# A change to a kernel

A Trainium2 kernel in Tile. Each change is traced through the code before it is run; then its result is given, and at the end why.

## The inputs

From the reference program:

~~~python
D_MODEL = 1024
BATCH = 1
SEQ = 512
DEPTH = 2
CHUNK = 64
Q_BLOCK = 128
EPS = 1e-6
ROPE_THETA = 10000.0
SB_HEAD_DIM = 64
SB_WIDTH = D_MODEL // 2
SB_HEADS = SB_WIDTH // SB_HEAD_DIM
DF_HEAD_DIM = 64
DF_WIDTH = D_MODEL - SB_WIDTH
DF_HEADS = DF_WIDTH // (2 * DF_HEAD_DIM)
MIX_WIDTH = SB_WIDTH + DF_WIDTH
PROJ_WIDTH = 3 * SB_WIDTH + 3 * DF_WIDTH
D_FF = 4 * D_MODEL
kernel_name = "hybrid_stickbreak_diffattn_sqrelu"
_drawn_inputs = setup_inputs
def setup_inputs(seed: int = 0) -> dict:
    key = jax.random.key(seed)
    ks = jax.random.split(key, 14)
    f32 = jnp.float32
    out_scale = (2.0 * DEPTH) ** -0.5
    x = jax.random.normal(ks[0], (BATCH, SEQ, D_MODEL), f32)
    w_in = jax.random.normal(ks[1], (DEPTH, D_MODEL, PROJ_WIDTH), f32) * D_MODEL ** -0.5
    w_o = jax.random.normal(ks[2], (DEPTH, MIX_WIDTH, D_MODEL), f32) * (MIX_WIDTH ** -0.5) * out_scale
    attn_norm = 1.0 + 0.02 * jax.random.normal(ks[3], (DEPTH, D_MODEL), f32)
    subln_norm = 1.0 + 0.02 * jax.random.normal(ks[4], (DEPTH, 2 * DF_HEAD_DIM), f32)
    lam_q1 = 0.1 * jax.random.normal(ks[5], (DEPTH, DF_HEAD_DIM), f32)
    lam_k1 = 0.1 * jax.random.normal(ks[6], (DEPTH, DF_HEAD_DIM), f32)
    lam_q2 = 0.1 * jax.random.normal(ks[7], (DEPTH, DF_HEAD_DIM), f32)
    lam_k2 = 0.1 * jax.random.normal(ks[8], (DEPTH, DF_HEAD_DIM), f32)
    mlp_norm = 1.0 + 0.02 * jax.random.normal(ks[9], (DEPTH, D_MODEL), f32)
    w_ff1 = jax.random.normal(ks[10], (DEPTH, D_MODEL, D_FF), f32) * D_MODEL ** -0.5
    w_ff2 = jax.random.normal(ks[11], (DEPTH, D_FF, D_MODEL), f32) * (D_FF ** -0.5) * out_scale
    final_norm = 1.0 + 0.02 * jax.random.normal(ks[12], (D_MODEL,), f32)
    return {"x": x, "w_in": w_in, "w_o": w_o, "attn_norm": attn_norm,
            "subln_norm": subln_norm, "lam_q1": lam_q1, "lam_k1": lam_k1,
            "lam_q2": lam_q2, "lam_k2": lam_k2, "mlp_norm": mlp_norm,
            "w_ff1": w_ff1, "w_ff2": w_ff2, "final_norm": final_norm}
def setup_inputs(seed=0):
    import zlib
    import numpy as np
    out = dict(_drawn_inputs(seed))
    spreads = {}
    factors = {'attn_norm': 4.3, 'subln_norm': 8.0, 'mlp_norm': 3.566, 'final_norm': 2.888}
    for name, (base, spread) in spreads.items():
        noise = np.random.default_rng([zlib.crc32(name.encode()), seed]).standard_normal(out[name].shape)
        drawn = base * np.exp(spread * noise) if base else spread * noise
        out[name] = __import__('jax').numpy.asarray(drawn.astype(out[name].dtype))
    for name, factor in factors.items():
        out[name] = (out[name] * factor).astype(out[name].dtype)
    return out
~~~

## The kernel

This version passes the check below. Parts that the changes do not touch are left out, as marked.

~~~python
import math
from contextlib import ExitStack
import concourse.bass as bass
import concourse.tile as tile
from concourse import mybir
from concourse.masks import make_identity
from concourse._compat import with_exitstack
F32 = mybir.dt.float32
F32R = mybir.dt.float32r
BF16 = mybir.dt.bfloat16
AF = mybir.ActivationFunctionType
ALU = mybir.AluOpType
AX = mybir.AxisListType
PSUM = bass.MemoryType.PSUM
P = 128
S = 512
D = 1024
L = 2
FF = 4096
KC = D // P
FC = FF // P
HC = FC // 2
# ... lines 23 to 30 stand in the diff
    units = []
    def qk(l, cq, ck, b):
        units.append(("p", l, cq + b * P))
        units.append(("p", l, ck + b * P))
    def vv(l, cb):
        for eh in range(2):
            for j in range(2):
                units.append(("v", l, cb + eh * 256, j))
    for l in range(L):
        for item in ORDER:
            if item[0] == "v":
                vv(l, DFV if item[1] == "d" else SBV)
            elif item[0] == "d":
                qk(l, DFQ, DFK, int(item[1]))
            else:
                qk(l, SBQ, SBK, int(item[1]))
        for half in (1, 0):
            for j in range(4):
                units.append(("o", l, half, j))
        for half in range(2):
            for f in range(HC):
                units.append(("1", l, half * HC + f))
# ... lines 53 to 90 stand in the diff
        i = self.used
        assert _UNITS[i][0] == kind
        self.used += 1
        self.do_split(i + 2)
        return self.tiles.pop(i)
@with_exitstack
def trunk(ctx, tc, xT, w, gains, lamv, cos, sin, out):
    nc = tc.nc
    cp = ctx.enter_context(tc.tile_pool(name="cp", bufs=1))
    wraw = ctx.enter_context(tc.tile_pool(name="wraw", bufs=3))
    wspl = ctx.enter_context(tc.tile_pool(name="wspl", bufs=2))
    ps = ctx.enter_context(tc.tile_pool(name="ps", bufs=2, space=PSUM))
    def bank(tag, name, bufs=2):
        return ps.tile([P, 512], F32, tag=tag, name=name, bufs=bufs)
    W = _Weights(nc, w, wraw, wspl)
# ... lines 106 to 115 stand in the diff
    nc.vector.memset(ones, 1.0)
    mhalf = cp.tile([P, 4], F32, tag="mhalf", name="mhalf")
    nc.vector.memset(mhalf, -0.5)
    edge = cp.tile([P, S], F32, tag="edge", name="edge")
    nc.gpsimd.memset(edge[:, 0:384], 0.0)
    nc.vector.tensor_copy(edge[:, 384:512], ident)
    ind = cp.tile([1, P], BF16, tag="ind", name="ind")
    nc.vector.memset(ind[:, 0:64], 1.0)
    nc.vector.memset(ind[:, 64:128], 0.0)
    neg = cp.tile([1, 64], BF16, tag="neg", name="neg")
# ... lines 126 to 155 stand in the diff
    sq = cp.tile([P, S], F32, tag="sq", name="sq")
    rcol = cp.tile([P, 4], F32, tag="rcol", name="rcol")
    rbc = cp.tile([P, S], F32, tag="rbc", name="rbc")
    ms = cp.tile([P, 4], F32, tag="ms", name="ms")
    chi = cp.tile([P, 4], F32R, tag="chi", name="chi")
    clo = cp.tile([P, 4], F32, tag="clo", name="clo")
    dg_hi = cp.tile([P, S], F32R, tag="dgh", name="dg_hi")
    dg_lo = cp.tile([P, S], F32R, tag="dgl", name="dg_lo")
    ones_r = cp.tile([P, P], F32R, tag="onesr", name="ones_r")
    nc.vector.memset(ones_r.bitcast(F32), 1.0)
    def split(hi, lo, src):
        nc.scalar.activation(hi, src, AF.Copy)
        nc.vector.tensor_tensor(out=lo, in0=src, in1=hi.bitcast(F32), op=ALU.subtract)
    def make_h(c, g):
        nc.scalar.activation(h_hi[:, c, :], x[:, c, :], AF.Copy, scale=g)
# ... lines 171 to 182 stand in the diff
            nc.tensor.matmul(pt[:, j : j + 1], src[:, j * P : (j + 1) * P], ones, start=True, stop=True)
        nc.vector.tensor_scalar(out=ms, in0=pt[:, 0:4], scalar1=inv_n, scalar2=EPS, op0=ALU.mult, op1=ALU.add)
        nc.gpsimd.tensor_tensor(out=col, in0=ms, in1=mhalf, op=ALU.pow)
        nc.vector.tensor_copy(chi, col)
        nc.vector.tensor_sub(clo, col, chi.bitcast(F32))
        idb = ident.unsqueeze(1).to_broadcast([P, 4, P])
        eng.tensor_mul(
            dg_hi.rearrange("p (j t) -> p j t", j=4), idb, chi.bitcast(F32).unsqueeze(2).to_broadcast([P, 4, P]))
        eng.tensor_mul(
            dg_lo.rearrange("p (j t) -> p j t", j=4), idb, clo.unsqueeze(2).to_broadcast([P, 4, P]))
    def rms_b(bc, name):
        pb = bank("t", "rb_" + name)
        nc.tensor.matmul(pb, ones_r, dg_hi, start=True, stop=False)
        nc.tensor.matmul(pb, ones_r, dg_lo, start=False, stop=True)
        nc.scalar.copy(bc, pb)
    def three(pt, a, b, first, last):
        ah, al = a
        bh, bl = b
        nc.tensor.matmul(pt, ah, bh, start=first, stop=False)
        nc.tensor.matmul(pt, ah, bl, start=False, stop=False)
        nc.tensor.matmul(pt, al, bh, start=False, stop=last)
    def hpair(c):
        return h_hi[:, c, :], h_lo[:, c, :]
    def wpair(u, c, n=P):
        return u[0][:, c * n : (c + 1) * n], u[1][:, c * n : (c + 1) * n]
    def block(name):
        pt = bank("mm", name, 3)
        u = W.next("p" if name[0] == "p" else "1")
        for c in range(KC):
# ... lines 212 to 217 stand in the diff
            a2 = actx.enter_context(tc.tile_pool(name=f"a2{l}", bufs=2))
            md_hi = ap_.tile([P, 4, S], F32R, tag="mdh", name=f"mdh{l}")
            md_lo = ap_.tile([P, 4, S], F32R, tag="mdl", name=f"mdl{l}")
            vs = ap_.tile([P, 4, 8, P], F32R, tag="vs", name=f"vs{l}")
            vd_hi = ap_.tile([P, 4, 512], F32R, tag="vdh", name=f"vdh{l}")
            vd_lo = ap_.tile([P, 4, 512], F32R, tag="vdl", name=f"vdl{l}")
            ms_hi, ms_lo = vd_hi, vd_lo
            zt = []
            for i in range(2):
                zh = ap_.tile([P, 512], F32R, tag=f"zh{i}", name=f"zh{l}_{i}")
                zl = ap_.tile([P, 512], F32R, tag=f"zl{i}", name=f"zl{l}_{i}")
                nc.gpsimd.memset(zh[:, 0:128].bitcast(F32), 0.0)
                nc.gpsimd.memset(zl[:, 0:128].bitcast(F32), 0.0)
                zt.append((zh, zl))
# ... lines 232 to 244 stand in the diff
                            c = 4 * j + cc
                            for tb in range(4):
                                hh = h_hi[:, c, tb * P : (tb + 1) * P]
                                hl = h_lo[:, c, tb * P : (tb + 1) * P]
# ... lines 249 to 282 stand in the diff
                    nc.scalar.activation(qa[0:64, :], t[0:64, :], AF.Copy, scale=SCALE)
                    nc.scalar.activation(qb[64:128, :], t[64:128, :], AF.Copy, scale=SCALE)
                    for lo, hi, src in ((qa[64:128, :], qa[0:64, :], t[0:64, :]),
                                        (qb[0:64, :], qb[64:128, :], t[64:128, :])):
                        nc.vector.scalar_tensor_tensor(
                            out=lo, in0=src, scalar=SCALE, in1=hi.bitcast(F32), op0=ALU.mult, op1=ALU.subtract)
                    return qa, qb
                ka = a2.tile([P, S], F32R, tag="ka", name="ka" + nm)
                kb = a2.tile([P, S], F32R, tag="kb", name="kb" + nm)
                kl = a2.tile([P, S], F32R, tag="kl", name="kl" + nm)
                nc.scalar.activation(ka[0:64, :], t[0:64, :], AF.Copy)
                nc.scalar.activation(kb[64:128, :], t[64:128, :], AF.Copy)
                for r0, hi in ((0, ka), (64, kb)):
                    nc.vector.tensor_tensor(
                        out=kl[r0 : r0 + 64, :], in0=t[r0 : r0 + 64, :], in1=hi[r0 : r0 + 64, :].bitcast(F32),
                        op=ALU.subtract)
                nc.scalar.activation(ka[64:128, :], t[0:64, :], AF.Copy)
                nc.scalar.activation(kb[0:64, :], t[64:128, :], AF.Copy)
                return ka, kb, kl
            def scores(pt, st, m, i, mask):
                wd = P * (i + 1)
                wp = max(wd, 256)
                q = st["q"][m]
                k = st["k"][m]
                kl = st["k"][2]
                rows = slice(64 * m, 64 * m + 64)
                qs = slice(i * P, (i + 1) * P)
                nc.tensor.matmul(pt[:, 0:wp], q[:, qs], k[:, 0:wp], start=True, stop=False)
                if mask:
                    nc.tensor.matmul(pt[:, wd - 64 : wd], ind, neg, start=False, stop=False)
# ... lines 313 to 327 stand in the diff
                    nc.gpsimd.memset(C[:, wd : wd + 1], 0.0)
                    nc.vector.tensor_tensor_scan(
                        out=C[:, 0:wd][:, ::-1], data0=keep[:, 0:wd][:, ::-1], data1=edge[:, S - wd : S][:, ::-1],
                        initial=0.0, op0=ALU.mult, op1=ALU.add)
                    nc.gpsimd.tensor_mul(sig[:, 0:wd], sig[:, 0:wd], C[:, 1 : wd + 1])
                    u["w"].append(sig)
# ... lines 334 to 340 stand in the diff
                    nm = f"{l}d{b}{i}"
                    sm = a2.tile([P, 6], F32, tag="sm", name="sm" + nm, bufs=4)
                    pr = []
# ... lines 344 to 350 stand in the diff
                            p[:, 0:wd], pt[:, 0:wd], AF.Exp, bias=sm[:, m : m + 1], accum_out=sm[:, 2 + m : 3 + m])
                        pr.append(p)
                    nc.vector.reciprocal(sm[:, 4:6], sm[:, 2:4])
                    nc.vector.tensor_mul(sm[:, 5:6], sm[:, 5:6], nlam[:, l : l + 1])
                    nc.gpsimd.tensor_mul(pr[0][:, 0:wd], pr[0][:, 0:wd], sm[:, 4:5].to_broadcast([P, wd]))
                    nc.vector.scalar_tensor_tensor(
                        out=pr[0][:, 0:wd], in0=pr[1][:, 0:wd], scalar=sm[:, 5:6], in1=pr[0][:, 0:wd],
                        op0=ALU.mult, op1=ALU.add)
                    u["w"].append(pr[0])
                    yield max(wd, 256) * 4 * MMC
            def s2(u):
                half = u["half"]
                nm = f"{l}{u['kind']}{u['b']}{u['m']}{half}"
                u["wT"] = {}
                for bk in range(half + 1):
                    zed = bk == half
                    pt = bank("t", f"T{nm}{bk}")
                    for kk in (1, 0):
                        kb = 2 * bk + kk
                        for qi in range(2):
                            if kb > 2 * half + qi:
                                continue
                            off = (1 - kk) * 256 + qi * P
                            nc.tensor.transpose(pt[:, off : off + P], u["w"][qi][:, kb * P : (kb + 1) * P], ident)
                    if zed:
                        zh, zl = zt[zn[0] % 2]
                        zn[0] += 1
                        a = 128
                    else:
                        zh = a2.tile([P, 512], F32R, tag="fh", name="fh" + nm, bufs=1)
                        zl = a2.tile([P, 512], F32R, tag="fl", name="fl" + nm, bufs=1)
                        a = 0
                    split(zh[:, a:512], zl[:, a:512], pt[:, a:512])
                    for kk in range(2):
                        u["wT"][2 * bk + kk] = (
                            zh[:, (1 - kk) * 256 : (2 - kk) * 256], zl[:, (1 - kk) * 256 : (2 - kk) * 256])
                yield (7 if half else 3) * 0.11
            heads = {}
            def s3(u):
                half, b, m, kind = u["half"], u["b"], u["m"], u["kind"]
                key = (kind, b, m)
                if half == 0:
                    heads[key] = bank("o", f"O{l}{kind}{b}{m}", 1)
                o = heads[key][:, half * 256 : half * 256 + 256]
                n = 2 * half + 2
                for kb in range(n):
                    wh, wl = u["wT"][kb]
                    if kind == "s":
                        v = vs[:, kb, 2 * b + m, :]
                        nc.tensor.matmul(o, v, wh, start=(kb == 0), stop=False)
                        nc.tensor.matmul(o, v, wl, start=False, stop=(kb == n - 1))
                    else:
                        three(o, (vd_hi[:, kb, b * P : (b + 1) * P], vd_lo[:, kb, b * P : (b + 1) * P]), (wh, wl),
                              kb == 0, kb == n - 1)
                if half == 1:
                    o = heads.pop(key)
                    if kind == "s":
                        if m == 0:
                            heads[("mt", b)] = a2.tile([P, S], F32, tag="mt", name=f"mt{l}{b}")
                        mt = heads[("mt", b)]
                        oc = a2.tile([64, S], F32, tag="oc", name=f"oc{l}{b}{m}")
                        nc.scalar.copy(oc, o[64:128, :])
                        nc.vector.tensor_add(mt[64 * m : 64 * m + 64, :], o[0:64, :], oc)
                        if m == 1:
                            split(ms_hi[:, b, :], ms_lo[:, b, :], mt)
                    else:
                        os_ = a2.tile([P, S], F32, tag="mt", name=f"os{l}{b}")
                        sqo = a2.tile([P, S], F32, tag="oc", name=f"sqo{l}{b}")
                        nc.scalar.activation(sqo, o, AF.Square)
                        nc.scalar.copy(os_, o)
                        rc = a2.tile([P, 4], F32, tag="rc", name=f"rc{l}{b}")
                        yield n * 256 * 3 * MMC
                        rms_a(sqo, 1.0 / P, rc, f"d{l}{b}", nc.gpsimd)
                        late.append((b, os_))
                        yield 0.3
                        return
                yield n * 256 * (2 if kind == "s" else 3) * MMC
            units = []
            for b in range(4):
                for half in range(2):
                    units.append({"kind": "d", "b": b, "m": 0, "half": half})
            for b in range(4):
# ... lines 433 to 439 stand in the diff
                rb = a2.tile([P, S], F32, tag="oc", name=f"rb{l}{b}")
                rms_b(rb, f"d{l}{b}")
                nc.vector.scalar_tensor_tensor(
                    out=os_, in0=os_, scalar=gsub[:, l : l + 1], in1=rb, op0=ALU.mult, op1=ALU.mult)
                split(md_hi[:, b, :], md_lo[:, b, :], os_)
# ... lines 445 to 473 stand in the diff
                    for dd in range(2):
                        db = 2 * j + dd
                        pt = bank("mm", f"wo{l}{half}{db}", 3)
                        for e in range(4):
                            a = u[0][:, e * 256 + dd * P : e * 256 + dd * P + P]
                            b_ = u[1][:, e * 256 + dd * P : e * 256 + dd * P + P]
                            mh, ml = (md_hi, md_lo) if half else (ms_hi, ms_lo)
                            three(pt, (a, b_), (mh[:, e, :], ml[:, e, :]), e == 0, e == 3)
                            if e == 1:
                                yield 6 * 0.216
                        nc.vector.tensor_add(x[:, db, :], x[:, db, :], pt)
                        if half == 0:
                            make_h(db, gcol("mlp", l, db))
                            add_sq(db, db == 0)
                        yield 6 * 0.216
            def dense():
# ... lines 490 to 496 stand in the diff
            at = attn()
            done = spent = 0.0
# ... lines 499 to 504 stand in the diff
                        live = False
                    elif c == 0:
                        break
# ... lines 508 to 513 stand in the diff
            for _ in wo(0):
                pass
        with ExitStack() as fctx:
            fp = fctx.enter_context(tc.tile_pool(name=f"ff{l}", bufs=20))
            f2 = fctx.enter_context(tc.tile_pool(name=f"f2{l}", bufs=2))
            last = l == L - 1
            def evict_u(pt, half, f, us):
                t = f2.tile([P, S], F32, tag="t", name=f"ft{l}{half}{f}")
                uu = f2.tile([P, S], F32, tag="u", name=f"fu{l}{half}{f}")
                hi = fp.tile([P, S], F32R, tag="uh", name=f"uh{l}{half}{f}")
                lo = fp.tile([P, S], F32R, tag="ul", name=f"ul{l}{half}{f}")
                nc.vector.scalar_tensor_tensor(out=t, in0=pt, scalar=0.0, in1=rbc, op0=ALU.max, op1=ALU.mult)
                nc.scalar.activation(uu, t, AF.Square)
                split(hi, lo, uu)
                us.append((hi, lo))
            for half in range(2):
                us = []
                for f in range(HC):
                    step = 0
                    for pt in block(f"f{l}_{half}_{f}"):
                        if half == 0 and (f, step) == (0, 3):
                            rms_a(ssq, 1.0 / D, rcol, f"m{l}", nc.vector)
                        if half == 0 and (f, step) == (1, 1):
                            rms_b(rbc, f"m{l}")
                        step += 1
                    if half == 0 and f == 0:
                        first = pt
# ... lines 541 to 569 stand in the diff
            blk = w_in[l, 512 * u[3] : 512 * u[3] + 512, u[2] : u[2] + 256]
        elif kind == "p":
# ... lines 572 to 584 stand in the diff
    gains = np.concatenate([an.reshape(L * KC, P), mn.reshape(L * KC, P), fn.reshape(KC, P), sn], 0)
    lam = np.stack([np.asarray(inputs[k]) for k in ("lam_q1", "lam_k1", "lam_q2", "lam_k2")], 1)
    inv = (1.0 / (np.float32(10000.0) ** (np.arange(0, 64, 2, dtype=np.float32) / np.float32(64)))).astype(np.float32)
    ang = (np.arange(S, dtype=np.float32)[None, :] * inv[:, None]).astype(np.float64)
    cs, sn_ = np.cos(ang).astype(np.float32), np.sin(ang).astype(np.float32)
    return {
        "xT": xT,
        "w": wu,
        "gains": np.ascontiguousarray(gains.T),
        "lamv": np.ascontiguousarray(lam.reshape(-1)),
        "cos": np.concatenate([cs] * 4, 0),
        "sin": np.concatenate([-sn_, sn_] * 2, 0),
    }
def kernel(**inputs):
# ... lines 599 to 606 left out
    for name, a in laid.items():
        arrays[f"in_{name}"] = a
        args.append(nc.dram_tensor(f"in_{name}", a.shape, _mybir.dt.from_np(a.dtype), kind="ExternalInput").ap())
    args.append(nc.dram_tensor("out_xT", (KC, P, S), F32, kind="ExternalOutput").ap())
# ... lines 611 to 615 left out
~~~

## The check

Each version is built for the chip and then run in the instruction-level simulator with its race detector on. The run must end, and the outputs must be finite and agree with the reference within bounds. A version can fail by a data race, a semaphore race, a deadlock, NaN or inf, wrong values, a read of memory that it has not written, or a refusal by the build. The simulator fills memory that was never written with NaN and refuses most reads of bytes that still belong to an earlier tile. Tile gives a tile its slot at its first write; tiles of one tag take their slots in the order in which the code first writes them, while other ready work may be reordered; a deadlock over slots is found when the kernel is built.

## Change 1, to the kernel above

~~~diff
--- before.py
+++ after.py
@@ -23,8 +23,11 @@
 EPS = 1e-6
 SCALE = 0.125
 NEG = -1.0e30
+END = 2
 MMC = 0.000422
 ORDER = ("vd", "d0", "d1", "d2", "vs", "d3", "s0", "s1", "s2", "s3")
+LAG2, LAG3, KSB = 2, 3, 7
+DLY_R, DLY_D, DLY_S = 3.5, 3.0, 3.5
 LEAD, TAIL, ATT, DENSE = 20.0, 2.0, 54.0, 145.0
 SBQ, SBK, SBV, DFQ, DFK, DFV = (i * 512 for i in range(6))
 def _unit_list():
@@ -53,38 +56,51 @@
             for db in range(KC):
                 for s in range(2):
                     units.append(("2", l, half, db, s))
+            if (l, half) == (L - 1, 1):
+                for f in range(FC - END, FC):
+                    units.append(("e", l, f))
     return units
 _UNITS = _unit_list()
+def _ff2_rows(u):
+    n = HC - END if (u[1], u[2]) == (L - 1, 1) else HC
+    a = u[2] * HC + u[4] * (n // 2)
+    return a, a + n // 2
 class _Weights:
     def __init__(self, nc, dram, rawp, splp):
         self.nc, self.dram, self.rawp, self.splp = nc, dram, rawp, splp
         self.loaded = self.split = self.used = 0
         self.raw, self.tiles = {}, {}
         self.depth = 3
+    def parts(self, i):
+        u = _UNITS[i]
+        if u[0] == "2":
+            a, b = _ff2_rows(u)
+            return [(0, (b - a) * P)]
+        return [(0, 1024)]
     def load(self, n):
         while self.loaded < min(n, len(_UNITS)):
             i = self.loaded
             t = self.rawp.tile([P, 1024], F32, tag="raw", name=f"raw{i}")
-            if i < 2:
-                self.nc.sync.dma_start(t[:, 0:512], self.dram[i][:, 0:512])
-                self.nc.sync.dma_start(t[:, 512:1024], self.dram[i][:, 512:1024])
-            else:
-                self.nc.sync.dma_start(t, self.dram[i])
+            for a, b in self.parts(i):
+                self.nc.sync.dma_start(t[:, a:b], self.dram[i][:, a:b])
             self.raw[i] = t
             self.loaded += 1
+    def split_part(self, i, a, b):
+        nc = self.nc
+        if i not in self.tiles:
+            hi = self.splp.tile([P, 1024], F32R, tag="whi", name=f"whi{i}")
+            lo = self.splp.tile([P, 1024], F32R, tag="wlo", name=f"wlo{i}")
+            self.tiles[i] = (hi, lo)
+        hi, lo = self.tiles[i]
+        raw = self.raw[i]
+        nc.scalar.activation(hi[:, a:b], raw[:, a:b], AF.Copy)
+        nc.vector.tensor_tensor(out=lo[:, a:b], in0=raw[:, a:b], in1=hi[:, a:b].bitcast(F32), op=ALU.subtract)
     def do_split(self, n):
-        nc = self.nc
         while self.split < min(n, len(_UNITS)):
             i = self.split
             self.load(i + 1)
-            hi = self.splp.tile([P, 1024], F32R, tag="whi", name=f"whi{i}")
-            lo = self.splp.tile([P, 1024], F32R, tag="wlo", name=f"wlo{i}")
-            raw = self.raw.pop(i)
-            parts = ((0, 512), (512, 1024)) if i < 2 else ((0, 1024),)
-            for a, b in parts:
-                nc.scalar.activation(hi[:, a:b], raw[:, a:b], AF.Copy)
-                nc.vector.tensor_tensor(out=lo[:, a:b], in0=raw[:, a:b], in1=hi[:, a:b].bitcast(F32), op=ALU.subtract)
-            self.tiles[i] = (hi, lo)
+            for a, b in self.parts(i):
+                self.split_part(i, a, b)
             self.split += 1
             self.load(i + self.depth)
     def next(self, kind):
@@ -106,10 +122,13 @@
     x = cp.tile([P, KC, S], F32, tag="x", name="x")
     g_all = cp.tile([P, 42], F32, tag="g", name="g_all")
     nc.scalar.dma_start(g_all, gains)
-    nc.scalar.dma_start(x[:, 0, :], xT[0])
-    W.load(1)
-    for c in range(1, KC):
-        nc.scalar.dma_start(x[:, c, :], xT[c])
+    raws = [wraw.tile([P, 1024], F32, tag="raw", name=f"raw{i}") for i in range(2)]
+    for c in range(KC):
+        i, a = c // 4, (c % 4) * 256
+        nc.sync.dma_start(x[:, c, :], xT[c])
+        nc.sync.dma_start(raws[i][:, a : a + 256], w[i][:, a : a + 256])
+    W.raw = dict(enumerate(raws))
+    W.loaded = 2
     ident = cp.tile([P, P], F32, tag="ident", name="ident")
     make_identity(nc, ident)
     ones = cp.tile([P, 1], F32, tag="ones", name="ones")
@@ -126,30 +145,11 @@
     nc.vector.memset(neg, NEG)
     cos_t = cp.tile([P, S], F32, tag="cos", name="cos_t")
     sin_t = cp.tile([P, S], F32, tag="sin", name="sin_t")
-    nc.gpsimd.dma_start(cos_t, cos)
-    nc.gpsimd.dma_start(sin_t, sin)
     def gcol(which, l, c):
         i = {"attn": l * 8, "mlp": 16 + l * 8, "final": 32, "sub": 40 + l}[which] + c
         return g_all[:, i : i + 1]
     nlam = cp.tile([P, L], F32, tag="nlam", name="nlam")
     gsub = cp.tile([P, L], F32, tag="gsub", name="gsub")
-    with tc.tile_pool(name="lamp", bufs=1) as lp:
-        lam_in = lp.tile([P, L * 4 * 64], F32, tag="lamin", name="lam_in")
-        nc.gpsimd.dma_start(lam_in, lamv.partition_broadcast(P))
-        lam4 = lam_in.rearrange("p (l j d) -> p l j d", l=L, j=4)
-        lam_pr = lp.tile([P, L, 2, 64], F32, tag="lampr", name="lam_pr")
-        lam_sm = lp.tile([P, L, 2], F32, tag="lamsm", name="lam_sm")
-        lam_ex = lp.tile([P, L, 2], F32, tag="lamex", name="lam_ex")
-        for l in range(L):
-            for m in range(2):
-                nc.vector.tensor_mul(lam_pr[:, l, m, :], lam4[:, l, 2 * m, :], lam4[:, l, 2 * m + 1, :])
-                nc.vector.tensor_reduce(out=lam_sm[:, l, m : m + 1], in_=lam_pr[:, l, m, :], axis=AX.X, op=ALU.add)
-        nc.scalar.activation(lam_ex.rearrange("p l m -> p (l m)"), lam_sm.rearrange("p l m -> p (l m)"), AF.Exp)
-        for l in range(L):
-            li = 0.8 - 0.6 * math.exp(-0.3 * l)
-            nc.vector.tensor_sub(nlam[:, l : l + 1], lam_ex[:, l, 1:2], lam_ex[:, l, 0:1])
-            nc.vector.tensor_scalar_add(nlam[:, l : l + 1], nlam[:, l : l + 1], -li)
-            nc.vector.tensor_scalar_mul(gsub[:, l : l + 1], gcol("sub", l, 0), 1.0 - li)
     h_hi = cp.tile([P, KC, S], F32R, tag="h_hi", name="h_hi")
     h_lo = cp.tile([P, KC, S], F32R, tag="h_lo", name="h_lo")
     ssq = cp.tile([P, S], F32, tag="ssq", name="ssq")
@@ -171,12 +171,12 @@
         nc.vector.scalar_tensor_tensor(
             out=h_lo[:, c, :], in0=x[:, c, :], scalar=g, in1=h_hi[:, c, :].bitcast(F32),
             op0=ALU.mult, op1=ALU.subtract)
-    def add_sq(c, first):
+    def add_sq(c, first, eng=nc.gpsimd):
         if first:
             nc.scalar.activation(ssq, x[:, c, :], AF.Square)
         else:
             nc.scalar.activation(sq, x[:, c, :], AF.Square)
-            nc.gpsimd.tensor_tensor(out=ssq, in0=ssq, in1=sq, op=ALU.add)
+            eng.tensor_tensor(out=ssq, in0=ssq, in1=sq, op=ALU.add)
     def rms_a(src, inv_n, col, name, eng):
         pt = bank("t", "rs_" + name)
         for j in range(4):
@@ -212,6 +212,61 @@
             three(pt, wpair(u, c), hpair(c), c == 0, c == KC - 1)
             if c % 2 == 1:
                 yield pt if c == KC - 1 else None
+    def constants(a2):
+        nc.sync.dma_start(cos_t, cos)
+        nc.sync.dma_start(sin_t, sin)
+        lam_in = a2.tile([P, L * 4 * 64], F32, tag="t", name="lam_in")
+        nc.sync.dma_start(lam_in, lamv.partition_broadcast(P))
+        lam4 = lam_in.rearrange("p (l j d) -> p l j d", l=L, j=4)
+        lam_pr = a2.tile([P, L, 2, 128], F32, tag="t", name="lam_pr")[:, :, :, 0:64]
+        lam_sm = cp.tile([P, L, 2], F32, tag="lamsm", name="lam_sm")
+        lam_ex = cp.tile([P, L, 2], F32, tag="lamex", name="lam_ex")
+        for l in range(L):
+            for m in range(2):
+                nc.vector.tensor_mul(lam_pr[:, l, m, :], lam4[:, l, 2 * m, :], lam4[:, l, 2 * m + 1, :])
+                nc.vector.tensor_reduce(out=lam_sm[:, l, m : m + 1], in_=lam_pr[:, l, m, :], axis=AX.X, op=ALU.add)
+        nc.scalar.activation(lam_ex.rearrange("p l m -> p (l m)"), lam_sm.rearrange("p l m -> p (l m)"), AF.Exp)
+        for l in range(L):
+            li = 0.8 - 0.6 * math.exp(-0.3 * l)
+            nc.vector.tensor_sub(nlam[:, l : l + 1], lam_ex[:, l, 1:2], lam_ex[:, l, 0:1])
+            nc.vector.tensor_scalar_add(nlam[:, l : l + 1], nlam[:, l : l + 1], -li)
+            nc.vector.tensor_scalar_mul(gsub[:, l : l + 1], gcol("sub", l, 0), 1.0 - li)
+    def finale(us, pool):
+        ws = [W.next("e") for _ in range(END)]
+        for t in range(2):
+            tk = slice(256 * t, 256 * t + 256)
+            for db in range(KC):
+                pt = bank("mm", f"fe{t}{db}", 3)[:, 0:256]
+                for f in range(END):
+                    three(pt, wpair(ws[f], db), [r[:, tk] for r in us[f]], f == 0, f == END - 1)
+                nc.vector.tensor_add(x[:, db, tk], x[:, db, tk], pt)
+                if db == 0:
+                    nc.scalar.activation(ssq[:, tk], x[:, db, tk], AF.Square)
+                else:
+                    nc.scalar.activation(sq[:, tk], x[:, db, tk], AF.Square)
+                    nc.vector.tensor_add(ssq[:, tk], ssq[:, tk], sq[:, tk])
+                nc.scalar.activation(x[:, db, tk], x[:, db, tk], AF.Copy, scale=gcol("final", 0, db))
+        for t in range(2):
+            tk = slice(256 * t, 256 * t + 256)
+            pt = bank("t", f"rs_f{t}")
+            for j in range(2):
+                sl = slice(256 * t + j * P, 256 * t + j * P + P)
+                nc.tensor.matmul(pt[:, j : j + 1], ssq[:, sl], ones, start=True, stop=True)
+            m = pool.tile([P, 2], F32, tag="fm", name=f"fm{t}")
+            r = pool.tile([P, 2], F32, tag="fr", name=f"fr{t}")
+            nc.vector.tensor_scalar(out=m, in0=pt[:, 0:2], scalar1=1.0 / D, scalar2=EPS, op0=ALU.mult, op1=ALU.add)
+            nc.gpsimd.tensor_tensor(out=r, in0=m, in1=mhalf[:, 0:2], op=ALU.pow)
+            pb = bank("s", f"rb_f{t}")
+            for j in range(2):
+                nc.tensor.matmul(
+                    pb[:, j * P : (j + 1) * P], r[:, j : j + 1].to_broadcast([P, P]), ident, start=True, stop=True)
+            nc.scalar.copy(rbc[:, tk], pb[:, 0:256])
+            for c in range(0, KC, 2):
+                y = pool.tile([P, 2, 256], F32, tag="y", name=f"y{t}{c}", bufs=4)
+                for k in range(2):
+                    eng = nc.gpsimd if (c, k) in ((0, 1), (4, 0), (6, 1)) else nc.vector
+                    eng.tensor_mul(y[:, k, :], x[:, c + k, tk], rbc[:, tk])
+                nc.sync.dma_start(out[c : c + 2, :, tk].rearrange("c p t -> p c t"), y)
     for l in range(L):
         with ExitStack() as actx:
             ap_ = actx.enter_context(tc.tile_pool(name=f"at{l}", bufs=1))
@@ -232,13 +287,29 @@
             zn = [0]
             if l == 0:
                 for c in range(KC):
+                    W.split_part(c // 4, (c % 4) * 256, (c % 4) * 256 + 256)
                     make_h(c, gcol("attn", 0, c))
-                    add_sq(c, c == 0)
-                    if c == 0:
-                        W.do_split(1)
+                W.split = 2
+                W.load(3)
+                for c in range(KC):
+                    add_sq(c, c == 0, nc.vector)
+                constants(a2)
+            def vevict(kind, eh, pv):
+                for tb in range(4):
+                    r = rcol[:, tb : tb + 1]
+                    src = pv[tb // 2][:, (tb % 2) * 256 : (tb % 2) * 256 + 256]
+                    if kind == "d":
+                        hi, lo = (t[:, tb, eh * 256 : eh * 256 + 256] for t in (vd_hi, vd_lo))
+                    else:
+                        hi, lo = (vs[:, tb, eh * 4 : eh * 4 + 4, a : a + 64] for a in (0, 64))
+                        src = src.rearrange("p (h e) -> p h e", h=4)
+                    nc.scalar.activation(hi, src, AF.Copy, scale=r)
+                    nc.vector.scalar_tensor_tensor(
+                        out=lo, in0=src, scalar=r, in1=hi.bitcast(F32), op0=ALU.mult, op1=ALU.subtract)
             def vproj(kind, norm):
                 for eh in range(2):
-                    pv = [bank("mm", f"pv{l}{kind}{eh}{i}", 3) for i in range(2)]
+                    tags = (("mm", 3), ("s", 2) if norm and eh else ("mm", 3))
+                    pv = [bank(t, f"pv{l}{kind}{eh}{i}", n) for i, (t, n) in enumerate(tags)]
                     for j in range(2):
                         u = W.next("v")
                         for cc in range(4):
@@ -249,34 +320,40 @@
                                 o = pv[tb // 2][:, (tb % 2) * 256 : (tb % 2) * 256 + 256]
                                 three(o, (hh, hl), wpair(u, cc, 256), c == 0 and tb % 2 == 0, c == KC - 1 and tb % 2 == 1)
                             yield 12 * 0.108
-                        if norm and eh == 0 and j == 1:
-                            rms_a(ssq, 1.0 / D, rcol, f"a{l}", nc.vector)
-                    if norm and eh == 1:
+                            if norm and eh == 1 and c == 2:
+                                rms_a(ssq, 1.0 / D, rcol, f"a{l}", nc.vector)
+                                vevict(kind, 0, old)
+                    if norm and eh == 0:
+                        old = pv
+                        continue
+                    if norm:
                         rms_b(rbc, f"a{l}")
-                    for tb in range(4):
-                        r = rcol[:, tb : tb + 1]
-                        src = pv[tb // 2][:, (tb % 2) * 256 : (tb % 2) * 256 + 256]
-                        if kind == "d":
-                            hi, lo = (t[:, tb, eh * 256 : eh * 256 + 256] for t in (vd_hi, vd_lo))
-                        else:
-                            hi, lo = (vs[:, tb, eh * 4 : eh * 4 + 4, a : a + 64] for a in (0, 64))
-                            src = src.rearrange("p (h e) -> p h e", h=4)
-                        nc.scalar.activation(hi, src, AF.Copy, scale=r)
-                        nc.vector.scalar_tensor_tensor(
-                            out=lo, in0=src, scalar=r, in1=hi.bitcast(F32), op0=ALU.mult, op1=ALU.subtract)
+                    vevict(kind, eh, pv)
             stacks = {}
             def evict_qk(pt, kind, b, which):
                 nm = f"{l}{kind}{b}{which}"
-                t = a2.tile([P, S], F32, tag="t", name="t" + nm)
+                t = a2.tile([P, S], F32, tag="t", name="t" + nm, bufs=3)
                 nc.vector.tensor_mul(t, pt, rbc)
-                if kind == "d":
-                    sw = a2.tile([P, S], F32, tag="sw", name="sw" + nm, bufs=1)
-                    for a in (0, 64):
-                        nc.sync.dma_start(sw[a : a + 32, :], t[a + 32 : a + 64, :])
-                        nc.sync.dma_start(sw[a + 32 : a + 64, :], t[a : a + 32, :])
-                    nc.gpsimd.tensor_mul(t, t, cos_t)
+                if kind == "s":
+                    stacks[(kind, b, which)] = stack(t, nm, which)
+                    if which == "k":
+                        ready[(kind, b)] = clock[0] + DLY_S
+                    return
+                sw = a2.tile([P, S], F32, tag="sw", name="sw" + nm)
+                tc_ = a2.tile([P, S], F32, tag="t", name="c" + nm, bufs=3)
+                for a in (0, 64):
+                    nc.sync.dma_start(sw[a : a + 32, :], t[a + 32 : a + 64, :])
+                    nc.sync.dma_start(sw[a + 32 : a + 64, :], t[a : a + 32, :])
+                nc.gpsimd.tensor_mul(tc_, t, cos_t)
+                def rest():
                     nc.gpsimd.tensor_mul(sw, sw, sin_t)
-                    nc.vector.tensor_add(t, t, sw)
+                    nc.vector.tensor_add(tc_, tc_, sw)
+                    stacks[(kind, b, which)] = stack(tc_, nm, which)
+                    if which == "k":
+                        ready[(kind, b)] = clock[0] + DLY_D
+                later.append((clock[0] + DLY_R, rest))
+            later = []
+            def stack(t, nm, which):
                 if which == "q":
                     qa = a2.tile([P, S], F32R, tag="qa", name="qa" + nm)
                     qb = a2.tile([P, S], F32R, tag="qb", name="qb" + nm)
@@ -313,15 +390,15 @@
                 nc.tensor.matmul(pt[:, 0:wp], q[rows, qs], kl[rows, 0:wp], start=False, stop=True)
             def s1_sb(u):
                 b, m, half = u["b"], u["m"], u["half"]
-                st = stacks[("s", b)]
+                st = {w: stacks[("s", b, w)] for w in "qk"}
                 u["w"] = []
                 for i in (2 * half, 2 * half + 1):
                     wd = P * (i + 1)
                     nm = f"{l}s{b}{m}{i}"
                     pt = bank("s", "S" + nm)
                     scores(pt, st, m, i, False)
-                    keep = a2.tile([P, S], F32, tag="ks", name="keep" + nm, bufs=5)
-                    sig = a2.tile([P, S], F32, tag="ks", name="sig" + nm, bufs=5)
+                    keep = a2.tile([P, S], F32, tag="ks", name="keep" + nm, bufs=KSB)
+                    sig = a2.tile([P, S], F32, tag="ks", name="sig" + nm, bufs=KSB)
                     C = a2.tile([P, S + 1], F32, tag="C", name="C" + nm)
                     nc.scalar.activation(keep[:, 0:wd], pt[:, 0:wd], AF.Sigmoid, scale=-1.0)
                     nc.scalar.activation(sig[:, 0:wd], pt[:, 0:wd], AF.Sigmoid)
@@ -334,7 +411,7 @@
                     yield max(wd, 256) * 2 * MMC
             def s1_df(u):
                 b, half = u["b"], u["half"]
-                st = stacks[("d", b)]
+                st = {w: stacks[("d", b, w)] for w in "qk"}
                 u["w"] = []
                 for i in (2 * half, 2 * half + 1):
                     wd = P * (i + 1)
@@ -344,7 +421,7 @@
                     for m in range(2):
                         pt = bank("s", f"S{nm}{m}")
                         scores(pt, st, m, i, True)
-                        p = a2.tile([P, S], F32, tag="ks", name=f"p{nm}{m}", bufs=5)
+                        p = a2.tile([P, S], F32, tag="ks", name=f"p{nm}{m}", bufs=KSB)
                         nc.vector.tensor_reduce(
                             out=sm[:, m : m + 1], in_=pt[:, 0:wd], axis=AX.X, op=ALU.max, negate=True)
                         nc.scalar.activation(
@@ -433,7 +510,10 @@
                 for m in range(2):
                     for half in range(2):
                         units.append({"kind": "s", "b": b, "m": m, "half": half})
-            ready = set()
+            ready = {}
+            clock = [0.0]
+            def ok(key):
+                return ready.get(key, 1e9) <= clock[0]
             late = []
             def finish():
                 b, os_ = late.pop(0)
@@ -445,29 +525,26 @@
                 return 0.43
             def attn():
                 n = len(units)
-                for i in range(n + 2):
+                for i in range(n + LAG3):
                     fin = bool(late)
                     if i < n:
                         u = units[i]
-                        while (u["kind"], u["b"]) not in ready:
+                        while not ok((u["kind"], u["b"])):
                             yield 0
                         yield from (s1_sb if u["kind"] == "s" else s1_df)(u)
-                    if 0 <= i - 1 < n:
-                        yield from s2(units[i - 1])
+                    if 0 <= i - LAG2 < n:
+                        yield from s2(units[i - LAG2])
                     if fin:
                         yield finish()
-                    if 0 <= i - 2 < n:
-                        while "v" + units[i - 2]["kind"] not in ready:
+                    if 0 <= i - LAG3 < n:
+                        while not ok("v" + units[i - LAG3]["kind"]):
                             yield 0
-                        yield from s3(units[i - 2])
+                        yield from s3(units[i - LAG3])
             def qk(kind, b):
-                st = {}
                 for which in ("q", "k"):
                     for pt in block(f"p{l}{kind}{b}{which}"):
                         yield 6 * 0.216
-                    st[which] = evict_qk(pt, kind, b, which)
-                stacks[(kind, b)] = st
-                ready.add((kind, b))
+                    evict_qk(pt, kind, b, which)
             def wo(half):
                 for j in range(4):
                     u = W.next("o")
@@ -490,7 +567,7 @@
                 for item in ORDER:
                     if item[0] == "v":
                         yield from vproj(item[1], item[1] == "d")
-                        ready.add(item)
+                        ready[item] = clock[0] + 1.5
                     else:
                         yield from qk(item[0], int(item[1]))
                 yield from wo(1)
@@ -499,6 +576,9 @@
             live = True
             for cost in dense():
                 done += cost
+                clock[0] = done + spent
+                while later and later[0][0] <= clock[0]:
+                    later.pop(0)[1]()
                 while live and done - LEAD > 0 and spent < ATT * (done - LEAD) / (DENSE - LEAD - TAIL):
                     c = next(at, None)
                     if c is None:
@@ -508,6 +588,7 @@
                     else:
                         spent += c
             left = 0.0
+            clock[0] = 1e8
             for c in at:
                 left += c
             print("attn", l, "dense", done, "spent", spent, "left", left)
@@ -541,29 +622,25 @@
                         continue
                     for pt, f in ([(first, 0), (pt, 1)] if (half, f) == (0, 1) else [(pt, f)]):
                         evict_u(pt, half, f, us)
+                fin = last and half == 1
+                n = HC - END if fin else HC
                 for db in range(KC):
                     pt = bank("mm", f"f2_{l}{half}{db}", 3)
                     for s in range(2):
                         u = W.next("2")
-                        for f in range(8):
-                            three(pt, wpair(u, f), us[s * 8 + f], s == 0 and f == 0, s == 1 and f == 7)
+                        for f in range(n // 2):
+                            g = s * (n // 2) + f
+                            three(pt, wpair(u, f), us[g], g == 0, g == n - 1)
                     nc.vector.tensor_add(x[:, db, :], x[:, db, :], pt)
-                    if half == 1:
-                        if not last:
-                            make_h(db, gcol("attn", l + 1, db))
+                    if half == 1 and not last:
+                        make_h(db, gcol("attn", l + 1, db))
                         add_sq(db, db == 0)
-            if last:
-                rms_a(ssq, 1.0 / D, rcol, "fin", nc.vector)
-                rms_b(rbc, "fin")
-                for c in range(KC):
-                    y = f2.tile([P, S], F32, tag="y", name=f"y{c}", bufs=4)
-                    nc.vector.scalar_tensor_tensor(
-                        out=y, in0=x[:, c, :], scalar=gcol("final", 0, c), in1=rbc, op0=ALU.mult, op1=ALU.mult)
-                    nc.sync.dma_start(out[c], y)
+                if fin:
+                    finale(us[n:], f2)
 def _layout(inputs):
     import numpy as np
     w_in, w_o, w1, w2 = (np.asarray(inputs[k]) for k in ("w_in", "w_o", "w_ff1", "w_ff2"))
-    wu = np.empty((len(_UNITS), P, 1024), np.float32)
+    wu = np.zeros((len(_UNITS), P, 1024), np.float32)
     for i, u in enumerate(_UNITS):
         kind, l = u[0], u[1]
         if kind == "v":
@@ -572,13 +649,16 @@
             blk = w_in[l, :, u[2] : u[2] + P]
         elif kind == "o":
             blk = w_o[l, 512 * u[2] : 512 * u[2] + 512, 256 * u[3] : 256 * u[3] + 256]
+        elif kind == "e":
+            blk = w2[l, u[2] * P : u[2] * P + P]
         elif kind == "1":
             blk = w1[l, :, P * u[2] : P * u[2] + P]
         else:
-            r = (u[2] * HC + u[4] * 8) * P
-            blk = w2[l, r : r + 1024, P * u[3] : P * u[3] + P]
+            a, b = _ff2_rows(u)
+            blk = w2[l, a * P : b * P, P * u[3] : P * u[3] + P]
         n = blk.shape[1]
-        wu[i] = blk.reshape(-1, P, n).transpose(1, 0, 2).reshape(P, 1024)
+        m = blk.size // P
+        wu[i, :, :m] = blk.reshape(-1, P, n).transpose(1, 0, 2).reshape(P, m)
     x = np.asarray(inputs["x"])
     xT = np.ascontiguousarray(x.reshape(S, KC, P).transpose(1, 2, 0))
     an, mn, fn, sn = (np.asarray(inputs[k]) for k in ("attn_norm", "mlp_norm", "final_norm", "subln_norm"))
~~~

### Trace

1. The hunks in order:
   - Constants: END=2, LAG2=2, LAG3=3, KSB=7 and three delays.
   - Units: two "e" units are added. `_ff2_rows`, `parts` and `split_part` handle narrower units.
   - Start: x and the raw0/raw1 pieces are loaded on sync, interleaved.
   - The `lamp` pool and the cos/sin loads leave the prologue and return as `constants(a2)`.
   - `add_sq` gains an engine argument.
   - `finale` is new. It uses banks mm, t and s, and pool tags fm, fr and y.
   - `vproj` defers its first eviction. One accumulator moves to tag s.
   - `evict_qk` defers its rope tail. Tag t goes from 2 to 3 slots, sw from 1 to 2.
   - Tag ks goes from 5 to 7 slots. `ready` and `clock` become timed.
   - The attention lags grow. FF2 leaves two blocks to `finale`, and `_layout` follows.

2. Weight units. For (l, half) = (1, 1), n = 14, so `a = 16 + s*7`: rows 16..22, then 23..29. The load covers 7*128 = 896 columns, and `wpair(u, f)` runs f = 0..6 and ends at 896. The "e" units carry blocks 30 and 31, and `us[14:]` holds exactly those activations. An "e" block is [128, 1024], so `wpair(ws[f], db)` gives rows of the block against output columns db. Nothing unwritten is read.

3. Split slots. The first `W.next("e")` runs `do_split(N)`, so units N-2 and N-1 fill both `whi` slots, and N-3 has been used. At the start, `split_part` fills units 0 and 1 in 256-column parts, each from a loaded quarter. `W.split = 2` then makes the first `do_split(2)` empty. `W.load(3)` takes the third raw slot. These counts hold.

4. Constants. `lam_in` is 512 floats, 2048 B. `lam_pr` is [2, 2, 128], also 2048 B, sliced to 64. nlam and gsub are written before any attention emission, and cos_t and sin_t before the first `evict_qk`. Tag t is first requested with the pool's two buffers and later with `bufs=3`; the printed lines do not show how a mixed count is taken.

5. V projection. In the norm case eh 0 holds two mm banks; eh 1 takes the third mm bank and one s bank. Could the held banks block anything? At c == 2, `rms_a` uses tag t and `vevict(kind, 0, old)` frees the pair before the next mm request. Attention has not started, since `done` must pass LEAD. Banks total 3+2+2+1 = 8.

6. Deferred rope. A q eviction at T queues `rest` for T+3.5. Block k yields 1.296 four times, so `rest` runs at the third yield (3.9), before the k eviction. Tiles of t go tq, tcq, tk, tck, and each reused slot's last reader is already emitted. `later` is FIFO, so k's readiness implies that the q stack exists.

7. Lags. During s1(i), units i-1 and i-2 hold two ks tiles each. Unit i peaks at one held plus two live: 4+3 = 7 = KSB. The last d unit (7) reaches s3 at i = 10 and `finish` at i = 11, both inside s0's four units. Readiness of s0 comes near done = 95, while `wo(1)` starts near 124, so md is written first. The zh/zl and fh/fl relation between s2 and s3 keeps its distance of one unit.

8. Finale arithmetic. ssq is squared before x is scaled by the final gain, separately per token half. `r.to_broadcast` against ident gives r[n] on every partition. The GpSimd operands are all SBUF. The output is x * g * rms in the right layout.

9. Space. The attention phase grows by t 2048, sw 2048 and ks 4096, with two small tiles in cp. The total, in bytes per partition with 32-byte padding:
   - cp: x, h_hi and h_lo 49152. Edge, cos, sin, ssq, sq, rbc, dgh and dgl 16384. Small tiles: g 192, ident 512, ones_r 512, ind 256, neg 128 and ten of 32, together 1920. Sum 67456.
   - wraw 3*4096 = 12288; wspl 4*4096 = 16384. Running sum 96128.
   - at: mdh, mdl, vdh and vdl 32768; vs 4*8*128*4 = 16384; four z tiles 8192. Sum 57344, running 153472.
   - a2: t 6144, sw 4096, qa/qb/ka/kb/kl 20480, ks 14336, C 2*2080 = 4160, sm 128, fh and fl 4096, mt 4096, oc 4096, rc 64. Sum 61696.

   Total 215168.

10. The Trainium skill's SBUF page gives 224 KiB less 16 KiB of DMA-descriptor scratch, about 208 KiB usable: 212992. The total exceeds it by 2176 bytes. Could tag t count only two slots, from its first request? Then 213120 remains, still 128 over. Does the end of the `lamp` pool help? It was closed before attention and never part of this peak. The same sum for the earlier version gives 215168 - 8192 - 64 = 206912, which fits, so the method agrees with the passing code.

11. Could the scratch be absent, since no `gpsimd.dma_start` remains in printed lines? The page states the carveout as a fixed reserve. The lines of `kernel` that create the core object are left out. All pools of the peak (cp, wraw, wspl, at, a2) are open together, so no overlap of lifetimes lowers it.

12. The FF phase: 96128 + 81920 + t and u 8192 + y 8192 + fm and fr 128 = 194560, which fits.

13. Weighing: the schedules, slots and arithmetic of the change close. The attention peak of 215168 bytes does not fit 212992, on every schedule, and this is met at build, before any run. The remaining doubt is the exact size of the reserve. The forecast is a refusal for lack of SBUF space.

Verdict before the run: the build refuses it (chance of passing: 36 in 100).

### Result

The version was refused by the build.

~~~text
AssertionError: In a pool, same tags must have the same bufs, align_bytes and offset, but bufs 3 != 2 or align_bytes 32 != 32 or offset None != None for t
  line 577, in trunk: for cost in dense():
  line 572, in dense: yield from qk(item[0], int(item[1]))
  line 547, in qk: evict_qk(pt, kind, b, which)
  line 335, in evict_qk: t = a2.tile([P, S], F32, tag="t", name="t" + nm, bufs=3)
~~~

## Trying a fix

The message names tag t with "bufs 3 != 2"; alignment and offset agree. In layer 0, `constants(a2)` makes `lam_in` and `lam_pr` under tag t without a count, so the tag takes the two buffers of pool a2. After the V projection, `evict_qk` for the first q asks for t with `bufs=3`, the line that the message stops at. The change moved the two lambda tiles into this tag and raised the count in `evict_qk` only. Step 4 saw the mixed count and left it open. Every request must give one count. Three is what the deferred rope asks for, so the two lambda tiles should name it. The other tags of a2, f2 and the banks in the printed lines give one count each.

~~~diff
--- before.py
+++ after.py
@@ -216,8 +216,8 @@
         nc.sync.dma_start(cos_t, cos)
         nc.sync.dma_start(sin_t, sin)
-        lam_in = a2.tile([P, L * 4 * 64], F32, tag="t", name="lam_in")
+        lam_in = a2.tile([P, L * 4 * 64], F32, tag="t", name="lam_in", bufs=3)
         nc.sync.dma_start(lam_in, lamv.partition_broadcast(P))
         lam4 = lam_in.rearrange("p (l j d) -> p l j d", l=L, j=4)
-        lam_pr = a2.tile([P, L, 2, 128], F32, tag="t", name="lam_pr")[:, :, :, 0:64]
+        lam_pr = a2.tile([P, L, 2, 128], F32, tag="t", name="lam_pr", bufs=3)[:, :, :, 0:64]
         lam_sm = cp.tile([P, L, 2], F32, tag="lamsm", name="lam_sm")
         lam_ex = cp.tile([P, L, 2], F32, tag="lamex", name="lam_ex")
~~~

All four requests for tag t then say three, so this assertion cannot fire again. The patch adds no bytes to the trace's count, which already took three slots: 215168. The main risk is that this sum passes 212992 if the 16 KiB reserve applies, a fault that the assertion would have hidden. The lambda tiles are last read before the rope tiles need their slots. The space doubt keeps the chance near even. Chance of passing: 50 in 100.

The patched version was refused by the build.

~~~text
ValueError: Not enough space for pool "a20" with 60.25 kb per partition, max_allocated=0 in MemoryType.SB. There was 57.96875 kb per partition left
  Pool allocated at kernel.py:273
  line 692, in kernel: trunk(tc, *args)
~~~

### A second try, on top of the first

The first fault is gone, and the space fault that it hid shows. Pool a20 asks for 60.25 kb, which is 61696 bytes, step 9's sum for a2. There are 57.96875 kb left, 59360 bytes, so 2336 must go. The change added 8192 to a2: one slot of t, one of sw and two of ks. One slot, 2048, is too little. Step 7 gives ks seven tiles held at once, so ks stays. A rope tail queued at T runs by T+3.9, before the next eviction at T+5.18. Thus all readers of its tiles are emitted before the next t, sw and tc_ are written. Two t slots and one sw slot suffice, and 4096 bytes come free. The lambda tiles then return to the pool's two buffers.

~~~diff
--- before.py
+++ after.py
@@ -216,8 +216,8 @@
         nc.sync.dma_start(cos_t, cos)
         nc.sync.dma_start(sin_t, sin)
-        lam_in = a2.tile([P, L * 4 * 64], F32, tag="t", name="lam_in", bufs=3)
+        lam_in = a2.tile([P, L * 4 * 64], F32, tag="t", name="lam_in")
         nc.sync.dma_start(lam_in, lamv.partition_broadcast(P))
         lam4 = lam_in.rearrange("p (l j d) -> p l j d", l=L, j=4)
-        lam_pr = a2.tile([P, L, 2, 128], F32, tag="t", name="lam_pr", bufs=3)[:, :, :, 0:64]
+        lam_pr = a2.tile([P, L, 2, 128], F32, tag="t", name="lam_pr")[:, :, :, 0:64]
         lam_sm = cp.tile([P, L, 2], F32, tag="lamsm", name="lam_sm")
         lam_ex = cp.tile([P, L, 2], F32, tag="lamex", name="lam_ex")
@@ -333,5 +333,5 @@
             def evict_qk(pt, kind, b, which):
                 nm = f"{l}{kind}{b}{which}"
-                t = a2.tile([P, S], F32, tag="t", name="t" + nm, bufs=3)
+                t = a2.tile([P, S], F32, tag="t", name="t" + nm)
                 nc.vector.tensor_mul(t, pt, rbc)
                 if kind == "s":
@@ -340,6 +340,6 @@
                         ready[(kind, b)] = clock[0] + DLY_S
                     return
-                sw = a2.tile([P, S], F32, tag="sw", name="sw" + nm)
-                tc_ = a2.tile([P, S], F32, tag="t", name="c" + nm, bufs=3)
+                sw = a2.tile([P, S], F32, tag="sw", name="sw" + nm, bufs=1)
+                tc_ = a2.tile([P, S], F32, tag="t", name="c" + nm)
                 for a in (0, 64):
                     nc.sync.dma_start(sw[a : a + 32, :], t[a + 32 : a + 64, :])
~~~

Pool a20 falls to 57600 bytes, 1760 under the 59360 left, and layer 1 opens the same pools. The FF phase, 194560 by step 12, fits. Fewer slots bring waits, but each is on instructions already emitted, so the cut closes no cycle over t or sw. What remains is untested by any run: the longer lags over ks, the deferred V eviction and the numbers of `finale`. Chance of passing: 77 in 100.

The patched version passed the check.

The check confirms both cures: one count for `t`, and an a20 that fits. The last patch gives up the change's third `t` slot and second `sw` slot, so buffering ahead; the deferred tail stays. Not run on a chip. "runs by T+3.9" holds in dense cost only: `clock[0] = done + spent` can be later. The order stands. Whether fewer than seven ks slots would pass was not tried.

## Why change 1 failed

The first message gives the rule: within a pool, equal tags take equal counts, `align_bytes` and `offset`, and a missing count means the pool's default. Before the change the lambda tiles had their own pool `lamp`, and `t` had a single request. The second refusal gives the space rule: a pool must fit in what the pools open at that moment leave. The earlier attention peak, 206912 by step 9's method, did.

On a chip. The build refuses this version, so no program exists and nothing reaches a chip.

The trace in hindsight. The outcome was foretold for a reason that came second. Step 4 had the first fault, "two buffers and later with `bufs=3`", but left the rule open. Step 10's space sum was borne out by the second run.

Step 5, "Attention has not started, since `done` must pass LEAD": true at c == 2, but the sixteenth V yield brings done to 20.736, above 20; `ok` then holds attention back.

Step 6, "`rest` runs at the third yield (3.9)": the third yield is the latest. `clock[0] = done + spent`, so attention work can bring it to an earlier yield.

Step 13, "The remaining doubt is the exact size of the reserve", drops step 4's open question. Its "the schedules, slots and arithmetic of the change close" is false for the slots of `t`, whose two counts did not agree.

Step 9's 153472 and the build's 59360 make 212832 for the peak, 160 less than the 212992 that rests on the Trainium skill's SBUF page. The messages do not show whether the hand sum or the limit accounts for the 160. The patched version comes to 211072.

To carry over. When a change gives a tag an explicit `bufs`, or puts new tiles under an existing tag, list every `tile()` call with that tag in that pool, helpers included, and check that all resolve to the same count, and to the same `align_bytes` and `offset`; the pool's default counts as a value. When a change adds slots, also sum the pools that are open together against the space there is.
